# A change to a kernel

A Trainium2 kernel in raw Bass. Each change is traced through the code before it is run; then its result is given, and at the end why.

## The inputs

From the reference program:

~~~python
D_MODEL = 1024
BATCH = 1
SEQ = 256
DEPTH = 2
CTX_LEN = 256
GRID_W = 64
GLA_HEADS = 4
GLA_KEY = D_MODEL // 2
GLA_VAL = D_MODEL
GLA_DK = GLA_KEY // GLA_HEADS
GLA_DV = GLA_VAL // GLA_HEADS
GLA_GATE_RANK = 16
GLA_TAU = 16.0
GLA_CHUNK = 64
MLA_HEADS = D_MODEL // 128
MLA_Q_RANK = 3 * D_MODEL // 8
MLA_KV_RANK = D_MODEL // 4
MLA_NOPE = 128
MLA_ROPE = 64
MLA_V = 128
MLA_SCALE = (MLA_NOPE + MLA_ROPE) ** -0.5
ROPE_F = MLA_ROPE // 4
ROPE_BASE = 10000.0
Q_BLOCK = 128
CONV_CH = D_MODEL
CONV_WIDTH = 31
D_FF = 128 * ((8 * D_MODEL // 3 + 127) // 128)
FFN_CONV_WIDTH = 3
DN_ALPHA = (2.0 * DEPTH) ** 0.25
DN_BETA = (8.0 * DEPTH) ** -0.25
NORM_EPS = 1e-6
IN_SPLITS = (GLA_KEY, GLA_KEY, GLA_VAL, GLA_VAL, GLA_GATE_RANK, GLA_GATE_RANK,
             MLA_Q_RANK, MLA_KV_RANK, MLA_ROPE, 2 * CONV_CH, 3 * D_MODEL)
N_IN = sum(IN_SPLITS)
N_MIXERS = 4
HEAD_DIM = 64
N_HEADS = D_MODEL // HEAD_DIM
ROT_DIM = HEAD_DIM // 4
ROPE_THETA = 500000.0
N_HEADS_DIL = 8
def setup_inputs(seed=0):
    out = dict(first_inputs(seed))
    for name, value in second_inputs(seed + 1).items():
        if name != "x":
            out[name + "_2"] = value
    return out
def setup_inputs(seed=0):
    import zlib
    import numpy as np
    out = dict(_drawn_inputs(seed))
    spreads = {}
    factors = {'ctx': 7.696,
     'c_ctx': 4.781,
     'b_ada': 5.178,
     'b_in': 8.0,
     'gla_wa_f': 8.0,
     'gla_ba_f': 8.0,
     'gla_wa_b': 8.0,
     'gla_ba_b': 8.0,
     'gla_norm_g': 8.0,
     'mla_q_norm': 8.0,
     'mla_kv_norm': 8.0,
     'mla_wuq': 8.0,
     'mla_wukv': 3.214,
     'mla_wo': 2.933,
     'conv_db': 8.0,
     'conv_ln_g': 8.0,
     'conv_ln_b': 8.0,
     'ffn_db': 8.0,
     'g_ple_2': 7.563}
    for name, (base, spread) in spreads.items():
        noise = np.random.default_rng([zlib.crc32(name.encode()), seed]).standard_normal(out[name].shape)
        drawn = base * np.exp(spread * noise) if base else spread * noise
        out[name] = __import__('jax').numpy.asarray(drawn.astype(out[name].dtype))
    for name, factor in factors.items():
        out[name] = (out[name] * factor).astype(out[name].dtype)
    return out
~~~

## The kernel

This version passes the check below. Parts that the changes do not touch are left out, as marked.

~~~python
import math
from contextlib import ExitStack
import numpy as np
import concourse.bass as bass
from concourse import mybir
F32 = mybir.dt.float32
F32R = mybir.dt.float32r
U8 = mybir.dt.uint8
I32 = mybir.dt.int32
ALU = mybir.AluOpType
ACT = mybir.ActivationFunctionType
AX = mybir.AxisListType.X
P = 128
D = 1024
KD = D // P
# ... lines 16 to 18 left out
RING = 3
# ... lines 20 to 36 left out
C_Q, C_K, C_V, C_R, C_GR, C_CQ, C_CKV, C_KR, C_CA, C_CG, C_BG = (
    0, 512, 1024, 2048, 3072, 3104, 3488, 3744, 3808, 4832, 5856)
def shape_constants():
    i = np.arange(P)
    cols, at = ([], []), {}
    def add(name, m, late=0):
# ... lines 43 to 49 left out
        half = (r // 16) % 2
# ... lines 51 to 68 left out
    for s in LEVELS:
        same = (i[:, None] // (2 * s)) == (i[None, :] // (2 * s))
        late = (i // s) % 2 == 1
# ... lines 72 to 107 left out
class Plan:
# ... lines 109 to 114 left out
        self.first, self.count, self.chunk0 = {}, {}, {}
        self.units, self.unit_at, self.split_after = [], {}, {}
# ... lines 117 to 121 left out
        self.first[name], self.count[name] = len(self.tile_at), n
# ... lines 123 to 134 left out
    def gemm(self, name, chunks, split=lambda i: False, after=lambda j: None, done=0, total=0):
        if not done:
            self.reserve(name, total or sum(ends for _, ends in chunks))
            self.chunk0[name] = len(self.chunk_at)
        t = self.first[name] + done
        for i, (loads, ends) in enumerate(chunks):
            c = len(self.loads)
            if split(i):
                for j in range(ends):
                    self.unit_at[t + j] = len(self.units)
                    self.units.append((t + j, c, j))
                self.split_after[c] = len(self.units)
            self.loads.append(loads)
            self.chunk_at.append(None)
            for j in range(ends):
                self.place(t)
                t += 1
                if j == ends - 1:
                    self.chunk_at[c] = self.signals["gemm"]
                after(j)
            if not ends:
                self.signals["gemm"] += 1
                self.chunk_at[c] = self.signals["gemm"]
# ... lines 158 to 160 left out
        self.chunk0[name], t = len(self.chunk_at), self.first[name]
# ... lines 162 to 180 left out
    def last(self, name):
        return self.first[name] + self.count[name] - 1
def build(nc, a, consts, late_consts, masks, const_at, out):
    W = a
# ... lines 185 to 197 left out
    groups, where, r0 = [], {}, 0
    for name, ap in rows:
        where[name] = r0
        n, did = ap.shape[0], 0
        while did < n:
            k = min(n - did, P - r0 % P)
            groups.append((name, did, k, r0))
            did, r0 = did + k, r0 + k
# ... lines 206 to 216 left out
    TD, t_at = area(td_at, ("tmp_dve", [P, 4, 512]))
    UP, s_at = area(t_at, ("ffn_up", [P, 4, 2, SEQ + 2]))
    WA, BV, _ = area(t_at, ("gate_w", [P, 1024]), ("v_bias", [P, D]))
    SS, _ = area(t_at, ("gla_state", [P, 2, 4, DV]))
    PB, PT, _ = area(t_at, ("probs", [P, 2, 512]), ("probs_t", [P, 2, 512]))
# ... lines 222 to 227 left out
    Q, K, CF, CB, AT, E, _ = area(
        s_at, ("gla_q", [P, 4, 512]), ("gla_k", [P, 4, 512]), ("gla_cf", [P, 4, 512]), ("gla_cb", [P, 4, 512]),
        ("gla_att", [P, 2, 4, SEQ]), ("gla_e", [P, 2, 4, SEQ]))
    KT, _ = area(s_at + 4 * 8192, ("gla_kt", [P, 2, 2, 512]))
    CV, SQC, _ = area(base + KD * 4096, ("conv_out", [P, KD, 512]), ("conv_sq", [P, KD, 512]))
# ... lines 233 to 236 left out
    QN, KN, KR, VM, _ = area(s_at, ("mla_qn", [P, MH, 512]), ("mla_kn", [P, MH, 512]), ("mla_kr", [P, 512]),
                             ("mla_v", [P, 4, D]))
    QR = [QRT[:, i, :] for i in range(4)]
    CQ, _ = area(s_at, ("latents", [P, 5, 512]))
    CQS, _ = area(s_at + KD * 2048, ("latent_squares", [P, 5, 512]))
    SQB, _ = area(b_at, ("squares_b", [P, KD, 512]))
    SQG, _ = area(g_at, ("squares_g", [P, KD, 512]))
    H2N, LOS, _ = area(s_at, ("ffn_h_split", [P, FT1, 512], F32R), ("ffn_lo_s", [P, 3, 512], F32R))
# ... lines 245 to 248 left out
    MXH, MXL, _ = area(base, ("mix_a_hi", [P, KD, 512], F32R), ("mix_a_lo", [P, KD, 512], F32R))
    COH, GLO, _ = area(b_at, ("conv_hi", [P, KD, 512], F32R), ("merged_lo", [P, KD, 512], F32R))
    COL, _ = area(base + KD * 4096, ("conv_lo", [P, KD, 512], F32R))
    KH, _ = area(s_at + 32768, ("keys_a_hi", [P, KD, 512], F32R))
    KL, _ = area(base + KD * 4096, ("keys_a_lo", [P, KD, 512], F32R))
    WH1, WL1, _ = area(b_at, ("weights_hi_more", [P, 2, KD, P], F32R), ("weights_lo_more", [P, 2, KD, P], F32R))
    MOL, MOH, _ = area(s_at, ("mla_out_lo", [P, KD, 512], F32R), ("mla_out_hi", [P, KD, 512], F32R))
    XD = nc.dram_tensor("x_kept", (P, KD * 512), F32).ap()
    def weight_slot(name, hi_at, lo_at):
        return [area(at, (f"{name}_{part}", [P, KD, P], F32R))[0][:, :, :]
                for part, at in (("hi", hi_at), ("lo", lo_at))]
    SLOTS = {0: (WH[:, 0, :, :], WL[:, 0, :, :]), 1: (WH[:, 1, :, :], WL[:, 1, :, :]),
             12: (WH1[:, 0, :, :], WL1[:, 0, :, :]), 13: (WH1[:, 1, :, :], WL1[:, 1, :, :])}
    for name, slot_no, hi_at, lo_at in (
            ("conv_gate_w0", 3, s_at + 34816, s_at + 38912), ("conv_gate_w1", 4, s_at + 43008, s_at + 47104),
            ("branch_w0", 6, base + 57344, base + 61440), ("branch_w1", 7, td_at + 4096, td_at - 8192),
# ... lines 265 to 270 stand in the diff
        ("ple_t", [P, 2, SEQ]), ("ple_rows", [P, 2, SEQ]), ("b2_cos", [P, SEQ]), ("b2_sin", [P, SEQ]))
    HN, _ = area(s_at, ("ff_h", [P, 16, 512], F32R))
    Y, SQ2, _ = area(g_at, ("b2_y", [P, KD, SEQ]), ("b2_sq", [P, KD, SEQ]))
# ... lines 274 to 277 left out
    XS, _ = area(t_at, ("stick_arg", [P, 2, 2, 384]))
    PD, _ = area(t_at, ("dil_probs", [P, 2, 768]))
# ... lines 280 to 285 left out
    def hidden_lo(m):
        if m < 16:
            return LOB[:, m, :]
# ... lines 289 to 295 stand in the diff
            v = u - late
            return 3 + v if v < 2 else 6 + v % 2 if v < 32 else 9 + v % 2
        if u < branch:
            return 3 + u - first
        if u < mix_out:
            return 6 + (u - branch) % 2
        if u < up:
            return 8 if (u - mix_out) % 2 == 0 else 6
        i = u - up
# ... lines 305 to 310 stand in the diff
        t = pl.units[u][0]
        for l in range(2):
            v = pl.first[f"v{l}"]
# ... lines 314 to 316 left out
    def unit_before(u):
        s = unit_slot(u)
        return max((v for v in range(u) if unit_slot(v) in OVERLAP.get(s, (s,))), default=None)
    def unit_parts(u):
        return SLOTS[unit_slot(u)]
# ... lines 322 to 327 left out
    def mix_halves(l, m):
        return (AN[:, m, SEQ:512], AN[:, m, 0:SEQ]) if l else (MXH[:, m, :], MXL[:, m, :])
# ... lines 330 to 335 left out
    def low_on_pool(v):
        first = pl.narrow_first["sqk"]
        return v >= first + 4 and v % 2 == 1
# ... lines 339 to 341 left out
    def cn(name, n0=0, n=None):
        late, c0, w = const_at[name]
        return (C2 if late else CN)[:, c0 + n0:c0 + (w if n is None else n0 + n)]
    def vec(name, m=0, n=1):
        return VEC[:, where[name] + m:where[name] + m + n]
    pl = Plan()
    def cols_chunk(w, c0, n=256):
        kt = w.shape[0] // P
        return [((0, kt, n), w.rearrange("(t p) n -> p t n", p=P)[:, :, c0:c0 + n])]
    def cols_phase(name, w, c0, n, split=True):
        ch = []
        for c in range(0, n, 256):
            k = min(256, n - c)
            ch.append((cols_chunk(w, c0 + c, k), k // P))
        pl.gemm(name, ch, lambda i: split)
    def value_phase(name, w, c0s, ends=2, split=True):
        pl.gemm(name, [(cols_chunk(w, c0), ends) for c0 in c0s], lambda i: split)
# ... lines 359 to 365 stand in the diff
        w = W["w_ada"][l].rearrange("(t p) n -> p t n", p=P)[:, :, b * 512:(b + 1) * 512]
        pl.gemm(f"ada{l}.{b}" if h else f"ada{l}.{b}.0", [([((0, 4, 512), w[:, 4 * h:4 * h + 4, :])], h)])
    ada_late = [(0, b) for b in range(4, 12)] + [(1, b) for b in range(12)]
# ... lines 369 to 395 left out
    for l in range(2):
        win = W["w_in"][l]
# ... lines 398 to 407 left out
    def gla_tiles(l):
        pl.on("side", *mixer_side)
        for c0 in sets[l]:
            pl.tiles(f"ga{l}.{c0}.qk", 2)
            for i, (s, d) in enumerate(steps):
# ... lines 413 to 415 left out
    def window_tiles(l):
        win = W["w_in"][l].rearrange("(t p) n -> p t n", p=P)
        for items in window[l]:
            for what, *of in items:
# ... lines 420 to 422 left out
                elif what == "a":
                    m = of[0]
                    pl.gemm(f"conv{l}.{m}", [([(("pair", j), win[:, :, c + m * P:c + (m + 1) * P])
                                               for j, c in enumerate((C_CA, C_CG))], 2)])
# ... lines 427 to 442 left out
    for l in range(2):
        win = W["w_in"][l]
        pl.on("gemm", *range(BANKS))
        cols_phase(f"gr{l}", win, C_GR, P, False)
        pl.gemm(f"k{l}", [(cols_chunk(win, C_K), 2)], lambda i: l == 0, total=4)
        pl.tiles(f"z{l}", 8)
        pl.gemm(f"k{l}", [(cols_chunk(win, C_K + 256), 2)], lambda i: True, done=2)
        cols_phase(f"q{l}", win, C_Q, 512)
        value_phase(f"v{l}", win, range(C_V, C_V + D, 256), 2)
        pl.tiles(f"kt{l}", 4)
        pl.tiles(f"st{l}", 4)
        gla_tiles(l)
# ... lines 455 to 467 stand in the diff
        pl.tiles(f"cln{l}", 2)
        pl.on("gemm", *mixer_gemm[l])
        branch_phase(f"co{l}", W["conv_wo"][l], win, C_BG + 2 * D, (0,))
# ... lines 471 to 481 left out
        branch_phase(f"co{l}", W["conv_wo"][l], win, C_BG + 2 * D, range(1, KD))
        branch_phase(f"mo{l}", W["mla_wo"][l], win, C_BG + D, (0, 2, 4, 6, 1, 3, 5, 7))
        pl.on("gemm", *range(BANKS))
        cols_phase(f"wout{l}", W["w_out"][l], 0, D)
        pl.tiles(f"ln1_{l}", 2)
        ch = []
        for c in range(0, FF1, 256):
            ch += [(cols_chunk(W["ffn_wup"][l], c), 2), (cols_chunk(W["ffn_wup"][l], FF1 + c), 2)]
# ... lines 490 to 497 left out
    for l in range(2):
        pl.on("side", 7)
        pl.tiles(f"mpre{l}", 1)
        if l == 0:
            pl.on("gemm", *range(7))
            ws = W["w_in_sb_2"][0]
            pl.narrow_gemm("sqk", [(cols_chunk(ws, c), (1, 1)) for c in range(0, 2 * D, 256)], "cols")
            pl.narrow_gemm("sv", [(cols_chunk(ws, c), (0, 1)) for c in range(2 * D, 3 * D, 256)], "rows")
# ... lines 506 to 550 left out
        wo = W["w_ff_out_2"][l].rearrange("(t p) n -> p t n", p=P)
# ... lines 552 to 567 left out
    pe_done = {"gemm": nc.alloc_semaphore("pe_done"), "side": nc.alloc_semaphore("side_done")}
    bank_free = [nc.alloc_semaphore(f"bank_free{b}") for b in range(BANKS)]
    ring_in = [nc.alloc_semaphore(f"ring_in{s}") for s in range(RING)]
    events = {}
    def ev(name):
        if name not in events:
            events[name] = nc.alloc_semaphore(name)
        return events[name]
    def done(t):
        strand, count = pl.tile_at[t]
        return pe_done[strand], count
    def made(t):
        return pe_done[pl.tile_at[t][0]], 1
# ... lines 581 to 584 left out
    def bank(t, n0=0, n1=512):
        return PS[:, pl.tile_bank[t], n0:n1]
# ... lines 587 to 613 left out
    F, N = pl.first, pl.count
# ... lines 615 to 617 left out
    def gate_tile(name, m):
        return F[f"{name}.{m // 2 * 2}"] + m % 2
# ... lines 620 to 639 left out
    def _(sp):
        for i, c in enumerate((a["c"][0], a["c_ctx"])):
            sp.dma_start(CT[:, i, :], c.rearrange("(t p) -> p t", p=P), allow_slow_non_contiguous=True).then_inc(ev("c_in"), 16)
        def small_loads(n):
# ... lines 644 to 650 left out
            for l in range(2):
                if n == pl.chunk0[f"gr{l}"]:
                    if l:
                        sp.wait_ge(*done(pl.last("down0")))
                    sp.dma_start(BV[:, :], a["b_in"][l, C_V:C_V + D].partition_broadcast(P))\
                        .then_inc(ev("v_bias_in"), 16)
            if n == pl.chunk0["sqk"] + RING:
                sp.wait_ge(*done(pl.last("ln2_1")))
# ... lines 659 to 667 left out
        for n, loads in enumerate(pl.loads):
            small_loads(n)
            if n >= RING:
                if n - RING in pl.split_after:
                    sp.wait_ge(ev("w_lo"), pl.split_after[n - RING])
# ... lines 673 to 675 left out
                else:
                    sp.wait_ge(pe_done["gemm"], pl.chunk_at[n - RING])
            for spec, src in loads:
                sp.dma_start(part(n, spec), src).then_inc(ring_in[n % RING], 16)
# ... lines 680 to 690 left out
        half = (kt + 1) // 2
# ... lines 692 to 701 left out
    def _(pool):
# ... lines 703 to 719 left out
        pool.dma_start(XD, X[:, :, :].rearrange("p k n -> p (k n)")).then_inc(ev("x_saved"), 16)
        pool.wait_ge(ev("x_saved"), 16)
        pool.wait_ge(*done(pl.last("mo0.6")))
        pool.dma_start(X[:, :, :].rearrange("p k n -> p (k n)"), XD).then_inc(ev("x_back"), 16)
        pool.wait_ge(*done(pl.last("down0")))
        pool.memset(WA[0:96, :], 0.0).then_inc(ev("zeroed"), 1)
        gate_weights(1)
        for v in range(len(pl.narrow)):
            if low_on_pool(v):
                _, w, kn = narrow_weights(v)
                pool.wait_ge(ev("narrow_hi"), v + 1)
                pool.tensor_tensor(NL[:, v % 4, 0:kn, :], w, NH[:, v % 4, 0:kn, :].bitcast(F32),
                                   ALU.subtract).then_inc(ev("narrow_lo_pool"), 1)
    @block.tensor
    def _(pe):
        def start_tile(t):
            if pl.tile_use[t] > 1:
                pe.wait_ge(bank_free[pl.tile_bank[t]], pl.tile_use[t] - 1)
        def arrived(n):
            pe.wait_ge(ring_in[n % RING], ring_count[n])
        def parts(t, n, ready, tokens=None):
# ... lines 741 to 744 left out
            for tok in range(tokens or 1):
                for k in range(KD):
                    if ready:
                        ready(k)
                    for w, x in ((wh, AH), (wh, AL), (wl, AH)):
                        first, last = k == 0 and w is wh and x is AH, k == KD - 1 and w is wl
# ... lines 751 to 756 left out
        def product3(t, l, halves, ready=None, n=None):
            u = pl.unit_at[t]
            pe.wait_ge(ev("w_lo"), u + 1)
            start_tile(t)
            wh, wl = unit_parts(u)
            out = bank(t, 0, n or toks(l))
            for k in range(KD):
                if ready:
                    ready(k)
                hi, lo = halves(l, k)
                pe.matmul(out, wh[:, k, :], hi, start=k == 0, stop=False)
                pe.matmul(out, wh[:, k, :], lo, start=False, stop=False)
                mm = pe.matmul(out, wl[:, k, :], hi, start=False, stop=k == KD - 1)
            mm.then_inc(*made(t))
# ... lines 771 to 786 left out
        def branch_split(name, l, halves, event, chosen):
            for half in chosen:
                for j in range(2):
# ... lines 790 to 793 left out
                    else:
                        product3(t, l, mix_halves, (lambda k: pe.wait_ge(ev("mix_lo"), KD * l + k + 1))
# ... lines 796 to 803 left out
        def cols_a(name, n, skip=0):
            if F[name] not in pl.unit_at:
                cols(name, KD, AF, n, skip=skip)
                return
            for t in range(F[name] + skip, F[name] + N[name]):
                parts(t, n, None)
# ... lines 810 to 839 left out
        def cols(name, kt, opnd, n, ready=None, after=lambda i: None, skip=0):
            c, t, seen = pl.chunk0[name] + skip // 2, F[name] + skip, 0
            while t <= pl.last(name):
                arrived(c)
                spec = pl.loads[c][0][0]
                tiles = 1 if spec[0] == "half" else spec[2] // P
                w = part(c, (0, kt, tiles * P))
                for j in range(tiles):
# ... lines 848 to 854 left out
                    seen = 1
# ... lines 856 to 882 left out
        def squares(t):
            ready = counter("squares", KD)
# ... lines 885 to 894 left out
        def narrow_cols(name, ready=None, add=None, idle=0):
# ... lines 896 to 943 left out
        def narrow_down(l, ready):
            for m in range(KD):
# ... lines 946 to 948 left out
                for j in range(4):
                    v = pl.narrow_first[f"down{l}"] + 4 * m + j
                    pe.wait_ge(*low_made(v))
                    for i in range(narrow_weights(v)[2]):
                        if m == 0:
                            ready(k)
                        first, last = k == 0, k == FT1 - 1
                        if l:
                            mm = thrice(bank(t, 0, SEQ), v, i, H2N[:, k, :], first, last)
                        else:
                            wh, wl = NH[:, v % 4, i, :], NL[:, v % 4, i, :]
                            pe.matmul(bank(t), wh, H2N[:, k, :], start=first, stop=False)
                            pe.matmul(bank(t), wh, hidden_lo(k), start=False, stop=False)
                            mm = pe.matmul(bank(t), wl, H2N[:, k, :], start=False, stop=last)
                        k += 1
                    mm.then_inc(*made(t))
        def narrow_deep(name, half, ready, add=None):
            for m in range(KD):
# ... lines 967 to 969 left out
                for j in range(2):
                    v = pl.narrow_first[f"{name}.{half}"] + 2 * m + j
                    pe.wait_ge(*low_made(v))
                    for k in range(KD):
                        if m == 0:
                            ready(KD * j + k)
# ... lines 976 to 979 left out
            if add:
                add(KD - 1)
        def branch(name, opnd, n, ready, halves=range(KD)):
# ... lines 983 to 998 stand in the diff
        def run(gen):
            for _ in gen:
                pass
# ... lines 1002 to 1007 left out
        def last_added(t, n, sq):
            for i, (src, event) in enumerate(((X, "resid_sum"), (sq, "resid_sq"))):
# ... lines 1010 to 1015 left out
        def sums(t, src, m0, m1, n, ready):
            start_tile(t)
            for m in range(m0, m1):
                ready(m)
                mm = pe.matmul(bank(t, 0, n), cn("ones"), src[:, m, 0:n], start=m == m0, stop=m == m1 - 1)
            mm.then_inc(*made(t))
        def turn(t, pairs):
            start_tile(t)
            for i, src in enumerate(pairs):
# ... lines 1025 to 1040 left out
        def ada(l, b, h):
            c, t = pl.chunk0[f"ada{l}.{b}" if h else f"ada{l}.{b}.0"], F[f"ada{l}.{b}"]
# ... lines 1043 to 1178 left out
        for l in range(2):
            n = toks(l)
            first_tiles(512, a_ready(), (f"gr{l}", 1), *([(f"k{l}", 2)] if l else []), idle=5 * l)
            if l == 0:
                for m in range(2):
                    product3(F["k0"] + m, 0, key_halves, None if m else lambda k: pe.wait_ge(ev("keys_lo"), k + 1), 512)
# ... lines 1185 to 1193 left out
            for m in range(2, 4):
                product3(F[f"k{l}"] + m, l, key_halves, n=512)
            for m in range(4):
                product3(F[f"q{l}"] + m, l, query_halves)
# ... lines 1198 to 1221 left out
            for n_step, _ in enumerate(gla(l)):
                for what, *of in window[l][n_step]:
                    if what == "ada":
                        ada_slot()
                    else:
                        m, half = of[0], what == "g"
                        t = F[f"conv{l}.{m}"] + half
                        arrived(pl.chunk0[f"conv{l}.{m}"])
                        start_tile(t)
                        w = part(pl.chunk0[f"conv{l}.{m}"], ("pair", half))
                        for k in range(KD):
                            mm = pe.matmul(bank(t, 0, n), w[:, k, :], AF[:, k, 0:n], start=k == 0, stop=k == KD - 1)
# ... lines 1234 to 1253 stand in the diff
            t = F[f"krr{l}"]
            start_tile(t)
            pe.wait_ge(*freed(F[f"kr{l}"]))
# ... lines 1257 to 1260 left out
            c, t = pl.chunk0[f"uq{l}"], F[f"uq{l}"]
            for hp in range(4):
                arrived(c)
# ... lines 1264 to 1278 left out
            c, t = pl.chunk0[f"ukv{l}"], F[f"ukv{l}"]
            arrived(c)
# ... lines 1281 to 1287 left out
            arrived(c + 1)
# ... lines 1289 to 1465 left out
    def _(act):
        def op(dst, src, f, inc, **kw):
            act.activation(dst, src, f, **kw).then_inc(*inc)
# ... lines 1469 to 1482 left out
        n_split = [0]
        def split(u):
            assert n_split[0] == u
            n_split[0] += 1
            c, w = unit(u)
            act.wait_ge(ring_in[c % RING], ring_count[c])
            if unit_before(u) is not None:
                act.wait_ge(*done(unit_last(unit_before(u))))
            op(unit_parts(u)[0], w, ACT.Copy, (ev("w_hi"), 1))
        def product(t):
            if t in pl.unit_at:
                u = pl.unit_at[t]
                while n_split[0] <= u:
                    split(n_split[0])
            act.wait_ge(*done(t))
        n_narrow = [0]
        def narrow(u, more=3):
            while n_narrow[0] <= u + more and narrow_near(n_narrow[0], u):
# ... lines 1501 to 1503 left out
                act.wait_ge(ring_in[c % RING], ring_count[c])
                if v >= 4:
                    act.wait_ge(pe_done["gemm"], pl.narrow_done[v - 4])
                op(NH[:, v % 4, 0:kn, :], w, ACT.Copy, (ev("narrow_hi"), 1))
        def square(m):
            op(SQ2[:, m, :], X[:, m, 0:SEQ], ACT.Square, (ev("squares"), 1))
        def high(g, m):
            op(AN[:, m, 0:SEQ], X[:, m, 0:SEQ], ACT.Copy, (ev("n_hi"), 1), scale=vec(g, m))
        def operand2(k, g, t, x_made, squared=0):
            act.wait_ge(*done(pl.last(a_before[k])))
# ... lines 1514 to 1517 left out
                    square(m)
            deviation2(RS, t)
        def deviation2(x, t):
# ... lines 1521 to 1526 stand in the diff
                split(v)
        def modulated(dst, m, n_segs):
            for s in range(n_segs):
# ... lines 1530 to 1533 left out
        def operand(k, l, what, n_segs):
            def one(m):
                if m == 0:
                    act.wait_ge(*done(pl.last(a_before[k])))
                modulated(AF[:, m, :], m, n_segs).then_inc(ev("operand_a"), 1)
            return one
        def operand_split(l):
            hi = AN[:, :, 0:SEQ] if l else AH
            def one(m):
                if m == 0:
                    act.wait_ge(*done(pl.last(a_before[2 * l + 1])))
# ... lines 1545 to 1548 left out
                op(hi[:, m, :], TD[:, m % 2, 0:toks(l)], ACT.Copy, (ev("a_hi"), 1))
            return one
        def gates(name, l, off, n, keep=False):
            for m in range(KD):
                t = gate_tile(name, m)
# ... lines 1554 to 1653 left out
        def gla(l):
# ... lines 1655 to 1675 left out
            for n_step in range(n_steps):
# ... lines 1677 to 1694 left out
                if i == 15 and c0 == 0:
                    for d, cum in enumerate((CF, CB)):
                        act.wait_ge(*done(pl.last(f"ga{l}.{c0}.{12 + d}")))
# ... lines 1698 to 1714 left out
        for l in range(2):
            n = toks(l)
            if l == 0:
                act.wait_ge(*done(pl.last("vec")))
            else:
                act.wait_ge(*done(pl.last("down0")))
            act.wait_ge(ev("gate_w_in"), 96 * (l + 1))
            if l:
                act.wait_ge(*done(pl.last("ln2_0")))
            else:
                act.wait_ge(*done(pl.last("xin")))
            op(GW[0:96, :], WA[0:96, :], ACT.Copy, (ev("gate_w_hi"), 1))
            for m in range(KD):
                act.wait_ge(ev("operand_a"), KD * 2 * l + m + 1)
                op(KH[:, m, :], AF[:, m, :], ACT.Copy, (ev("keys_hi"), 1))
            if l == 0:
                split(n_split[0])
                split(n_split[0])
# ... lines 1733 to 1737 left out
            split(n_split[0])
            split(n_split[0])
            log_table()
            for m in range(8):
                if m in z_splits(l):
                    split(n_split[0])
# ... lines 1744 to 1753 left out
            while n_split[0] <= pl.unit_at[pl.last(f"v{l}")]:
                split(n_split[0])
# ... lines 1756 to 1759 left out
            for i in range(4):
                t = F[f"kt{l}"] + i
                act.wait_ge(*done(t))
                op(KT[:, i // 2, i % 2, :], bank(t), ACT.Copy, free(t))
            act.wait_ge(*freed(pl.last(f"v{l}")))
            for i in range(4):
                t = F[f"st{l}"] + i
                act.wait_ge(*done(t))
                op(SS[:, i // 2, 2 * (i % 2):2 * (i % 2) + 2, :], bank(t).rearrange("p (h e) -> p h e", h=2),
                   ACT.Copy, free(t))
            for n_step, _ in enumerate(gla(l)):
                for what, *of in due(l, n_step):
                    gla_item(l, what, of)
# ... lines 1773 to 1780 stand in the diff
                if m >= 2:
                    act.wait_ge(*freed(F[f"r{l}.{m // 2 - 1}"] + m % 2))
                act.activation(TA[:, m % 2, 0:n], bank(t, 0, n), ACT.Sigmoid,
                               bias=vec(f"br{l}", m)).then_inc(ev("r_sig"), 1)
                if l == 0:
# ... lines 1786 to 1803 stand in the diff
                act.activation(CQ[:, m, 0:nn], bank(t, 0, nn), ACT.Identity, bias=b)
                op(CQS[:, m, 0:nn], bank(t, 0, nn), ACT.Square, free(t), bias=b)
            for m in range(3):
# ... lines 1807 to 1813 left out
            if l:
                act.wait_ge(*done(F["kr1"]))
                for m in range(KD):
                    op(mix_halves(l, m)[0], AF[:, m, 0:n], ACT.Copy, (ev("mix_hi"), 1))
            split(n_split[0])
            split(n_split[0])
# ... lines 1820 to 1829 left out
            def conv_high(m):
                act.wait_ge(ev("conv_ready"), KD * l + m + 1)
                op(conv_halves(l, m)[0], CV[:, m, 0:n], ACT.Copy, (ev("conv_hi"), 1))
            for i in range(12):
# ... lines 1834 to 1837 left out
                op(dst, bank(t, 0, n), ACT.Copy, free(t))
# ... lines 1839 to 1842 left out
            for i in range(16):
# ... lines 1844 to 1846 left out
                op(dst, bank(t), ACT.Copy, free(t))
# ... lines 1848 to 1863 left out
            def filler(name, q):
                if name == "mo":
                    if q == 0:
                        act.wait_ge(*done(pl.last(f"co{l}.7")))
# ... lines 1868 to 1989 left out
        for l in range(2):
            def updated(m):
                act.wait_ge(ev("resid2"), resid2[0] + m + 1)
            if l == 0:
# ... lines 1994 to 2003 left out
                def trunk(m):
                    if m == 0:
                        act.wait_ge(*done(pl.last(a_before[4])))
                        act.wait_ge(*freed(pl.last("ln2_1")))
# ... lines 2008 to 2123 left out
            if l == 0:
                updated(6)
                square(6)
                act.wait_ge(*done(pl.last(a_before[7])))
# ... lines 2128 to 2139 left out
    def _(dve):
# ... lines 2141 to 2145 left out
        tt, stt, ts = dve.tensor_tensor, dve.scalar_tensor_tensor, dve.tensor_scalar
# ... lines 2147 to 2168 left out
        def moments(t, n, spare=1, ahead=lambda: None):
# ... lines 2170 to 2175 left out
            stt(rs, bank(t + 1, 0, n), 1.0 / D, squared, ALU.mult, ALU.subtract).then_inc(*free(t + 1))
            dve.wait_ge(*freed(t + 1))
            root(rs, ahead)
        def merge(name, n, first, kept=False):
            for m in range(KD):
                t = value_tile(name, m)
                dve.wait_ge(*done(t))
                dve.wait_ge(*freed(gate_tile(name, m)))
                dst = G if first else TD
                d = m if first else 0
                gate = CV[:, m, 0:n] if kept else TA[:, 2 + m % 2, 0:n]
                tt(dst[:, d, 0:n], bank(t, 0, n), gate, ALU.mult).then_inc(*free(t))
# ... lines 2188 to 2194 left out
        def narrow(u, more=3):
            while n_narrow[0] <= u + more and narrow_near(n_narrow[0], u):
# ... lines 2197 to 2202 left out
                tt(NL[:, v % 4, 0:kn, :], w, NH[:, v % 4, 0:kn, :].bitcast(F32), ALU.subtract).then_inc(ev("narrow_lo"), 1)
        n_low = [0]
        def lows(u):
            while n_low[0] <= min(u, len(pl.units) - 1):
                v = n_low[0]
                n_low[0] += 1
                hi, lo = unit_parts(v)
                dve.wait_ge(ev("w_hi"), v + 1)
                tt(lo, unit(v)[1], hi.bitcast(F32), ALU.subtract).then_inc(ev("w_lo"), 1)
# ... lines 2212 to 2316 left out
        for l in range(2):
# ... lines 2318 to 2321 left out
            def gate_weights():
                dve.wait_ge(ev("gate_w_hi"), l + 1)
                tt(GW[32:64, :], WA[32:64, :], GW[32:64, :].bitcast(F32), ALU.subtract).then_inc(ev("gate_w_lo"), 1)
            if l:
                gate_weights()
            for m in range(KD):
# ... lines 2328 to 2330 left out
                tt(KL[:, m, :], AF[:, m, :], KH[:, m, :].bitcast(F32), ALU.subtract).then_inc(ev("keys_lo"), 1)
            t = F[f"gr{l}"]
            dve.wait_ge(ev("gate_rank_hi"), 2 * (l + 1))
            stt(GRP[64:96, :], bank(t)[0:32, :], VEC[0:32, where[f"bgr{l}"]:where[f"bgr{l}"] + 1],
                GRP[0:32, :].bitcast(F32), ALU.add, ALU.subtract).then_inc(*free(t))
# ... lines 2336 to 2350 left out
            for m in range(8):
# ... lines 2352 to 2366 left out
                else:
# ... lines 2368 to 2370 left out
                    stt(cum[:, SEQ:512], TD[:, 0, SEQ:512], TD[:, 1, 1:2], cum[:, SEQ:512], ALU.add,
                        ALU.subtract).then_inc(*free(t))
# ... lines 2373 to 2391 left out
            for d, (cum, at_) in enumerate(((CF, 511), (CB, SEQ))):
                tt(E[:, d, :, :], cum[:, :, at_:at_ + 1].broadcast_to([P, 4, SEQ]), cum[:, :, SEQ:512],
                   ALU.subtract).then_inc(ev("state_diff"), 1)
# ... lines 2395 to 2399 left out
            if l:
                dve.wait_ge(*done(pl.last("up0")))
# ... lines 2402 to 2428 left out
            todo, ready = taps(), [0]
# ... lines 2430 to 2442 left out
            def diff(n_step):
                c0, (s, d) = sets[l][n_step // 16], STEPS[n_step % 16]
                if n_step >= 4:
                    dve.wait_ge(*done(pl.last(f"ga{l}.{sets[l][(n_step - 4) // 16]}.{(n_step - 4) % 16}")))
                elif n_step < 2:
# ... lines 2448 to 2452 left out
                tt(e[:, :, :, queries], cum[:, :, :, queries], mid, ALU.subtract)
                tt(e[:, :, :, keys], mid, cum[:, :, :, keys], ALU.subtract).then_inc(ev("level_diff"), 1)
# ... lines 2455 to 2480 left out
            def normed(c0, g):
                n_dev[0] += 1
                dve.wait_ge(ev("gla_deviation"), n_dev[0])
                rs = TA[:, 2 * g, :]
                for j in range(2):
                    h = 2 * g + j
# ... lines 2487 to 2493 stand in the diff
                c0, i = sets[l][n_step // 16], n_step % 16
                if i >= 2:
                    pick(c0, i - 2)
                apply(n_step)
                fill(per_step)
# ... lines 2499 to 2504 left out
                for what, *of in due(l, n_step, 3):
                    if what == "g":
                        conv_in(*of)
                    elif what == "ada":
# ... lines 2509 to 2521 left out
            fill(2 * per_step)
            variance(0)
            normed(0, 0)
# ... lines 2525 to 2531 stand in the diff
                dve.wait_ge(*freed(t))
                if m == 0:
                    dve.wait_ge(ev("gla_normed"), 2 * (3 if l else 2))
                stt(B[:, m, 0:n], TD[:, 0, 0:n], vec(f"gn{l}", m), B[:, m, 0:n], ALU.mult,
                    ALU.mult).then_inc(ev("operand_b"), 1)
                dve.wait_ge(ev("operand_b"), 13 * l + m + 1)
                if l == 0:
                    ada_slot(m % 2)
# ... lines 2540 to 2556 stand in the diff
            lows(n_low[0] + 1)
            ts(KR[:, :], bank(t), vec(f"bkr{l}"), None, ALU.add).then_inc(*free(t))
            for i, (m0, m1, nn, name) in enumerate(((0, 3, n, "qn"), (3, 5, 512, "kvn"))):
                rms(F[f"cs{l}"] + i, nn, P * (m1 - m0), TD[:, 0, 0:nn])
                for m in range(m0, m1):
                    stt(B[:, m, 0:nn], CQ[:, m, 0:nn], vec(f"{name}{l}", m - m0), TD[:, 0, 0:nn], ALU.mult,
# ... lines 2563 to 2565 left out
            for m in range(KD):
                own(tt(CV[:, m, 0:n], CV[:, m, 0:n], TD[:, 2, 0:n], ALU.subtract))
# ... lines 2568 to 2577 left out
            for m in range(KD):
                hi, lo = conv_halves(l, m)
                dve.wait_ge(ev("conv_hi"), KD * l + m + 1)
                tt(lo, CV[:, m, 0:n], hi.bitcast(F32), ALU.subtract).then_inc(ev("conv_lo"), 1)
                if m == 5:
                    lows(n_low[0] + 1)
# ... lines 2584 to 2596 left out
            def mla_low(h):
                hi, lo = mla_halves(l, h)
                dve.wait_ge(ev("mla_hi"), KD * l + h + 1)
                tt(lo, (B if l else QN)[:, h, 0:n], hi.bitcast(F32), ALU.subtract).then_inc(ev("mla_lo"), 1)
# ... lines 2601 to 2635 left out
            def out_low(m):
                hi, lo = out_halves(l, m)
                dve.wait_ge(ev("out_hi"), KD * l + m + 1)
                tt(lo, G[:, m, 0:n], hi.bitcast(F32), ALU.subtract).then_inc(ev("out_lo"), 1)
# ... lines 2640 to 2668 left out
            def hidden_low(m):
                dve.wait_ge(ev("ffn_hi"), FT1 * l + m + 1)
                tt(H2N[:, m, SEQ:512] if l else hidden_lo(m), TD[:, 2 * (m % 2) + 1, 0:n],
                   H2N[:, m, 0:n].bitcast(F32), ALU.subtract).then_inc(ev("ffn_h"), 1)
# ... lines 2673 to 2690 left out
            def gated(m, convs):
                gate, value = gate_and_value(m)
# ... lines 2693 to 2746 left out
        def operand2(g, m):
            n_operand[0] += 1
            dve.wait_ge(ev("n_hi"), n_operand[0])
            stt(AN[:, m, SEQ:512], X[:, m, 0:SEQ], vec(g, m), AN[:, m, 0:SEQ].bitcast(F32), ALU.mult,
                ALU.subtract).then_inc(ev("operand_a"), 1)
# ... lines 2752 to 2764 left out
        for l in range(2):
# ... lines 2766 to 2774 left out
            if l == 0:
# ... lines 2776 to 2812 left out
                def argument(p):
# ... lines 2814 to 2818 left out
                    tt(x, ZS[:, p % 2, :, :], banks(t, 384), ALU.subtract).then_inc(*free(t))
                    dve.wait_ge(*freed(t))
                    ts(x, x, 0.0, None, ALU.min).then_inc(ev("stick_arg"), 1)
                def outputs(p):
                    t = F[f"so{p}"]
                    dve.wait_ge(*done(t))
                    if p == 0:
                        dve.wait_ge(*done(pl.last("wout1")))
# ... lines 2827 to 2888 left out
            for h in range(2):
                def low_half(m):
                    dve.wait_ge(ev("ff_hi"), FT2 * l + 16 * h + m + 1)
                    tt(HN[:, m, SEQ:512], TD[:, 2 + m % 2, 0:SEQ], HN[:, m, 0:SEQ].bitcast(F32),
                       ALU.subtract).then_inc(ev("ff_h"), 1)
# ... lines 2894 to 2945 left out
def kernel(**inputs):
# ... lines 2947 to 2951 left out
    early, late, masks, const_at = shape_constants()
# ... lines 2953 to 2962 left out
~~~

## The check

Each version is built for the chip and then run in the instruction-level simulator with its race detector on. The run must end, and the outputs must be finite and agree with the reference within bounds. A version can fail by a data race, a semaphore race, a deadlock, NaN or inf, wrong values, a read of memory that it has not written, or a refusal by the build. The simulator fills memory that was never written with NaN and refuses most reads of bytes that still belong to an earlier tile. The race detector takes semaphore waits and drains, with what follows from them, as order. Queue order serves between TensorE's matmuls and transposes, except in the row-tile case below; on another engine it does not order a compute instruction's write after an earlier compute instruction's read, whatever the distance. It also counts as data races, when nothing orders them, two engines on one PSUM bank and 32-partition quadrant, reads included; two matmuls from different row tiles of one tiling mode into one bank and quadrant; and two Pool instructions in which different Q7 cores both read or both write the same 16 partitions, the cores being counted from each operand's start partition. A wait on an engine's compute instruction covers its earlier compute instructions. Most reads of SBUF or PSUM bytes last written under another tensor's name are refused, padding included.

## Change 1, to the kernel above

~~~diff
--- before.py
+++ after.py
@@ -265,6 +265,8 @@
             ("mix_out_w", 8, base + 49152, base + 53248), ("up_w0", 9, s_at + 24576, s_at + 28672),
             ("up_w1", 10, s_at + 32768, s_at + 36864), ("up_w2", 11, s_at + 40960, s_at + 45056)):
         SLOTS[slot_no] = weight_slot(name, hi_at, lo_at)
+    for slot_no, hi_at, lo_at in ((16, s_at + 10240, s_at + 26624), (17, s_at + 30720, t_at)):
+        SLOTS[slot_no] = weight_slot(f"mix_w{slot_no - 16}", hi_at, lo_at)
     OVERLAP = {0: (0, 6, 8), 1: (1, 6, 8)}
     QK, V2, C2, PTK, P2, CS, SN, _ = area(
         s_at, ("b2_qk", [P, 24, SEQ]), ("b2_v", [P, 2, 1536]), ("late_consts", [P, late_consts.shape[1]]),
@@ -289,7 +291,10 @@
         return LOS[:, m - 16, :] if m < 19 else LOT[:, m - 19, :] if m < 21 else LOG[:, 0, :]
     def unit_slot(u):
         first, branch, mix_out, up, late = (pl.unit_at[pl.first[name]] for name in ("co0.0", "co0.1", "wout0", "up0", "co1.0"))
-        for l, end in enumerate((first, late)):
+        silu = mix_units()
+        if silu <= u < first:
+            return (3, 4, 16, 17)[(u - silu) % 4]
+        for l, end in enumerate((silu, late)):
             if key_units(l) <= u < end:
                 return (0, 1, 12, 13)[(u - key_units(l)) % 4]
         if u >= late:
@@ -305,6 +310,14 @@
         return 9 + i if i < 3 else (i - 3) % 2
     def z_splits(l):
         return (1, 2, 4, 5, 6, 7) if l else (3, 4, 5, 6, 7)
+    def mix_units():
+        return pl.unit_at[pl.first["r0.1"]]
+    def mix_reach(name, j=0):
+        t, c = pl.first[name] + j, pl.chunk0[name] + j // 2
+        ready = [v for v in range(mix_units(), pl.unit_at[pl.first["kr0"]] + 1) if pl.units[v][1] < c + RING]
+        seen = max((v for v in range(mix_units(), pl.unit_at[pl.first["kr0"]] + 1) if pl.units[v][0] < t),
+                   default=mix_units() - 1)
+        return min(seen + 4, max(ready, default=mix_units() - 1))
     def key_units(l):
         return pl.unit_at[pl.first[f"k{l}"] + 2 * l]
     def unit_last(u):
@@ -359,7 +372,7 @@
     def branch_phase(name, wo, win, c0, halves=range(KD)):
         for h in halves:
             pl.gemm(f"{name}.{h}", [(cols_chunk(wo if h % 2 else win, (0 if h % 2 else c0) + h // 2 * 256), 2)],
-                    split=lambda i: name[:2] != "wo",
+                    split=lambda i: name[:2] != "wo" or name == "wo0" and h % 2 == 0,
                     after=(lambda j: ada_slot(name[:2] == "wo" and j)) if name[2:] == "0" and (name != "co0" or h)
                     else lambda j: None)
     def ada_half(l, b, h):
@@ -455,13 +468,13 @@
         window_tiles(l)
         pl.on("gemm", *mixer_gemm[l])
         for j in range(4):
-            pl.gemm(f"r{l}.{j}", [(cols_chunk(win, C_R + 256 * j), 2)],
+            pl.gemm(f"r{l}.{j}", [(cols_chunk(win, C_R + 256 * j), 2)], lambda i: l == 0 and j > 0,
                     after=lambda j: None if l else ada_slot(j))
         branch_phase(f"wo{l}", W["gla_wo"][l], win, C_BG)
-        cols_phase(f"cq{l}", win, C_CQ, 384, False)
-        cols_phase(f"ckv{l}", win, C_CKV, 256, False)
+        cols_phase(f"cq{l}", win, C_CQ, 384, l == 0)
+        cols_phase(f"ckv{l}", win, C_CKV, 256, l == 0)
         kr = win.rearrange("(t p) n -> p t n", p=P)[:, :, C_KR:C_KR + 64]
-        pl.gemm(f"kr{l}", [([(("half", 0), kr), (("half", 1), kr)], 1)])
+        pl.gemm(f"kr{l}", [([(("half", 0), kr), (("half", 1), kr)], 1)], lambda i: l == 0)
         pl.on("side", *mixer_side)
         pl.tiles(f"cs{l}", 2)
         pl.tiles(f"krr{l}", 1)
@@ -983,16 +996,20 @@
             for half in halves:
                 gate = half % 2 == 0
                 c, t = pl.chunk0[f"{name}.{half}"], F[f"{name}.{half}"]
-                arrived(c)
+                if t not in pl.unit_at:
+                    arrived(c)
                 w = part(c, (0, KD, 256))
                 for j in range(2):
-                    start_tile(t + j)
-                    for k in range(KD):
-                        if half == 1 and j == 0:
-                            ready(k)
-                        mm = pe.matmul(bank(t + j, 0, n), w[:, k, j * P:(j + 1) * P],
-                                       (AF if gate else opnd)[:, k, 0:n], start=k == 0, stop=k == KD - 1)
-                    mm.then_inc(*made(t + j))
+                    if t in pl.unit_at:
+                        product3(t + j, 0, mix_halves)
+                    else:
+                        start_tile(t + j)
+                        for k in range(KD):
+                            if half == 1 and j == 0:
+                                ready(k)
+                            mm = pe.matmul(bank(t + j, 0, n), w[:, k, j * P:(j + 1) * P],
+                                           (AF if gate else opnd)[:, k, 0:n], start=k == 0, stop=k == KD - 1)
+                        mm.then_inc(*made(t + j))
                     if name[2:] == "0" and (name != "co0" or half):
                         ada_slot(name[:2] == "wo" and j)
                     yield
@@ -1234,20 +1251,27 @@
                         mm.then_inc(*made(t))
             for j in range(4):
                 c, t = pl.chunk0[f"r{l}.{j}"], F[f"r{l}.{j}"]
-                arrived(c)
+                if t not in pl.unit_at:
+                    arrived(c)
                 w = part(c, (0, KD, 256))
                 for j in range(2):
-                    start_tile(t + j)
-                    for k in range(KD):
-                        mm = pe.matmul(bank(t + j, 0, n), w[:, k, j * P:(j + 1) * P], AF[:, k, 0:n],
-                                       start=k == 0, stop=k == KD - 1)
-                    mm.then_inc(*made(t + j))
+                    if t + j in pl.unit_at:
+                        product3(t + j, 0, mix_halves, lambda k: pe.wait_ge(ev("mix_lo"), k + 1))
+                    else:
+                        start_tile(t + j)
+                        for k in range(KD):
+                            mm = pe.matmul(bank(t + j, 0, n), w[:, k, j * P:(j + 1) * P], AF[:, k, 0:n],
+                                           start=k == 0, stop=k == KD - 1)
+                        mm.then_inc(*made(t + j))
                     if l == 0:
                         ada_slot(j)
             run(branch(f"wo{l}", B, n, b_ready()))
-            cols_a(f"cq{l}", n)
-            cols_a(f"ckv{l}", 512)
-            cols_a(f"kr{l}", 512)
+            for name, nn in ((f"cq{l}", n), (f"ckv{l}", 512), (f"kr{l}", 512)):
+                if l:
+                    cols_a(name, nn)
+                else:
+                    for t in range(F[name], F[name] + N[name]):
+                        product3(t, 0, mix_halves)
             sums(F[f"cs{l}"], CQS, 0, 3, n, lambda m: pe.wait_ge(*freed(F[f"cq{l}"] + m)))
             sums(F[f"cs{l}"] + 1, CQS, 3, 5, 512, lambda m: pe.wait_ge(*freed(F[f"ckv{l}"] + m - 3)))
             run(conv_split(l, (0,)))
@@ -1521,6 +1545,9 @@
             act.wait_ge(*done(t))
             own(x, bank(t, 0, SEQ), ACT.Ln, scale=1.0 / D, bias=EPSC)
             op(x, x, ACT.Exp, free(t), scale=-0.5)
+        def splits(u):
+            while n_split[0] <= u:
+                split(n_split[0])
         def ahead(t):
             u, v = pl.unit_at[t], n_split[0]
             if v < len(pl.units) and unit_before(v) <= u and pl.units[v][1] < pl.units[u][1] + RING:
@@ -1773,8 +1800,16 @@
             for what, *of in due_late(l):
                 gla_item(l, what, of)
             deviation(l, 0)
+            if l == 0:
+                act.wait_ge(ev("x_saved"), 16)
+                for m in range(KD):
+                    op(MXH[:, m, :], AF[:, m, :], ACT.Copy, (ev("mix_hi"), 1))
+                act.wait_ge(*done(pl.last("st0")))
+                act.wait_ge(*done(pl.last("gs0.0")))
             for m in range(KD):
                 t = F[f"r{l}.{m // 2}"] + m % 2
+                if l == 0:
+                    splits(mix_reach(f"r0.{m // 2}", m % 2))
                 act.wait_ge(*done(t))
                 if m == 0:
                     act.wait_ge(ev("gla_normed"), 2 * (3 if l else 2))
@@ -1786,18 +1821,18 @@
                     ada_slot(m % 2)
             wo = gates(f"wo{l}", l, 0, n)
             for q in range(2 * KD):
+                if l == 0:
+                    splits(mix_reach(f"wo0.{q // 2}", q % 2))
                 if q % 4 < 2:
                     next(wo)
                 if l == 0:
-                    if q == 0:
-                        act.wait_ge(ev("x_saved"), 16)
-                    if q % 2:
-                        op(MXH[:, q // 2, :], AF[:, q // 2, :], ACT.Copy, (ev("mix_hi"), 1))
                     ada_slot(q % 2)
             def latent(m):
                 t = F[f"cq{l}"] + m if m < 3 else F[f"ckv{l}"] + m - 3
                 nn = n if m < 3 else 512
                 b = vec(f"bcq{l}", m) if m < 3 else vec(f"bckv{l}", m - 3)
+                if l == 0:
+                    splits(mix_reach(*(("cq0", m) if m < 3 else ("ckv0", m - 3))))
                 act.wait_ge(*done(t))
                 if m == 0:
                     act.wait_ge(*done(pl.last(f"gs{l}.0")))
@@ -2487,7 +2522,7 @@
                     o = B[:, 2 * h:2 * h + 2, c0:c0 + SEQ]
                     ins = tt(o, o, rs[:, j * SEQ:(j + 1) * SEQ].unsqueeze(1).broadcast_to([P, 2, SEQ]), ALU.mult)
                 ins.then_inc(ev("gla_normed"), 1)
-            per_step, per_silu, per_branch = ((3, 6, 7), (6, 5, 5))[l]
+            per_step, per_silu, per_branch = ((3, 4, 7), (6, 5, 5))[l]
             for n_step in range(3):
                 diff(n_step)
             for n_step in range(n_steps):
@@ -2525,7 +2560,13 @@
             normed(0, 1)
             for m in range(KD):
                 t = F[f"r{l}.{m // 2}"] + m % 2
+                if l == 0:
+                    lows(mix_reach(f"r0.{m // 2}", m % 2))
                 dve.wait_ge(*done(t))
+                if l == 0 and m == 1:
+                    for k in range(KD):
+                        dve.wait_ge(ev("mix_hi"), k + 1)
+                        tt(MXL[:, k, :], AF[:, k, :], MXH[:, k, :].bitcast(F32), ALU.subtract).then_inc(ev("mix_lo"), 1)
                 dve.wait_ge(ev("r_sig"), KD * l + m + 1)
                 stt(TD[:, 0, 0:n], bank(t, 0, n), vec(f"br{l}", m), TA[:, m % 2, 0:n], ALU.add,
                     ALU.mult).then_inc(*free(t))
@@ -2540,17 +2581,23 @@
                 fill(per_silu)
             wo = merge(f"wo{l}", n, True)
             for q in range(2 * KD):
+                if l == 0:
+                    lows(mix_reach(f"wo0.{q // 2}", q % 2))
                 if q % 4 >= 2:
                     next(wo)
                 if l == 0:
                     ada_slot(q % 2)
                 fill(per_branch)
+            if l == 0:
+                lows(mix_reach("cq0"))
             fill(TAPS * KD)
             totals(2, CV, n, lambda m: None)
+            if l == 0:
+                lows(pl.unit_at[F["kr0"]])
             totals(3, SQC, n, lambda m: dve.wait_ge(ev("conv_sq"), KD * l + m + 1))
             t = F[f"kr{l}"]
             dve.wait_ge(*done(t))
-            for m in range(KD):
+            for m in range(KD if l else 0):
                 hi, lo = mix_halves(l, m)
                 dve.wait_ge(ev("mix_hi"), KD * l + m + 1)
                 tt(lo, AF[:, m, 0:n], hi.bitcast(F32), ALU.subtract).then_inc(ev("mix_lo"), 1)
~~~

### Trace

**1. Hunks in order.**
- SLOTS 16 and 17: hi/lo at `s_at + 10240`/`s_at + 26624` and `s_at + 30720`/`t_at`, 8·128·4 = 4096 bytes each.
- `unit_slot`: units from `r0.1` up to `co0.0` cycle through 3, 4, 16, 17; the key range of layer 0 ends at `r0.1`.
- New `mix_units` and `mix_reach`.
- Plan: `r0.1..3`, even `wo0`, `cq0`, `ckv0`, `kr0` become split.
- PE: `branch`, the r loop and cq/ckv/kr use `product3` with MXH/MXL.
- Act: `splits`; MXH copies move before r; splits are added in the r, wo and latent loops.
- DVE: `lows` are added; MXL moves to m == 1; `per_silu` of layer 0 goes from 6 to 4; the layer 0 mix loop after kr is dropped.

**2. Unit numbers.** Let s be the first unit of `r0.1`. Then r0.1–3 are s..s+5, wo0.0 is s+6,7, wo0.2 s+8,9, wo0.4 s+10,11, wo0.6 s+12,13, cq0 s+14..16, ckv0 s+17,18, kr0 s+19, and co0.0 s+20,21. Slots: s→3, s+1→4, s+2→16, s+3→17. kr0 has 19 % 4 = 3, so slot 17. co0.0 takes `3 + u - first` = 3, 4, whose predecessors are s+16 and s+17; `unit_before` finds them because the same slot numbers are reused.

**3. Do the new slots hit live GLA data?** From `s_at`: Q 0–8192, K to 16384, CF to 24576, CB to 32768, AT to 40960, E to 49152. Slot 16 lies in K and CB, 17 in CB/AT and in `gla_state` at `t_at`, 3 and 4 in AT/E. Before the first new split Act runs `act.wait_ge(*done(pl.last("st0")))` and `act.wait_ge(*done(pl.last("gs0.0")))`. `gs0.0` belongs to the last set, c0 = 0, whose squares come after its attention, so PE reads of Q, K, AT and SS are covered, and the DVE and Act work feeding them follows from PE's waits. DVE writes lo only after `w_hi`, behind the same point. Could earlier code split s too soon? The printed earlier loop stops at `pl.unit_at[pl.last(f"v{l}")]`, which is s-1. The bodies of `gla` are left out.

**4. The latents.** CQ is 5·512·4 = 10240 bytes, so 0–10240; CQS is 16384–26624. Slot 16 hi is 10240–14336 and lo 26624–30720; 17 hi is 30720–34816; slot 3 starts at 34816. All disjoint.

**5. KR against slot 17.** KR is at 32768–34816, inside slot 17 hi. The DVE writes `ts(KR[:, :], bank(t), ...)` after `dve.wait_ge(*done(t))` with t = kr0. The last user of slot 17 is kr0 itself, so PE's reads are over. DVE's own read of that hi is also ordered: it increments `w_lo`, PE waits on it in `product3`, and kr0's completion returns to the DVE. QN (0–16384) and KN (16384–32768) are filled from uq/ukv products, later in PE order than ckv0 and kr0. PB/PT at `t_at` belong to the later attention. `gate_w` of layer 1 gets its memset after `down0`.

**6. MXH earlier.** MXH covers `base`..+16384, and X is saved through `x_saved`; Act waits `ev("x_saved"), 16` before the first copy. The wait moved with the writes. MXL occupies `base + 16384`..+32768; CV begins at `base + 32768`, so the unfinished taps do not write there. MXL is now written after `done` of r0.0's second tile, instead of after kr0. Any PE use of those bytes for keys, queries or values precedes that tile. The hidden declarations near `base` are not printed; no printed conflicting access is found.

**7. Counts.** `mix_hi` gets 8 from Act and DVE waits k+1 = 1..8; `mix_lo` gets 8 and PE waits 1..8 at r0.1. Layer 1 keeps `KD * l + m + 1`, 9..16: `range(KD if l else 0)` skips only layer 0 and Act's `if l:` copy is unchanged. co0 waits 1..8, already met. wo0 and cq0 need no further wait, as PE passed mix_lo 8.

**8. Deadlock at r.** At m = 0, `mix_reach("r0.0")` gives at most s+3, limited to chunks below c+3; if r0.1 lies further on because of ada chunks, it gives s-1 and nothing is split. At m = 1 the DVE waits r0.0's second tile, which is unsplit, then builds MXL from copies Act made before. At m = 2, reach includes r0.1's own chunk. Act's `split(s)` needs the ring slot of a chunk at most c-1, which PE or `w_lo` already releases. Act then waits r0.1; PE needs `w_lo`, which DVE supplies through `lows(mix_reach(...))` before its own `done` wait. No cycle.

**9. Middle trip, wo0.1 at q = 2.** seen = s+7, so reach is at most s+11. Splitting s+11 waits `done` of s+7, the second wo0.0 tile, whose low half DVE made at or before q = 1 (reach at q = 1 is bounded by s+10 and includes its own chunk). DVE's q = 2 merge waits wo0.1, which is unsplit; its ring slot awaits a chunk three back, already released. At q = 4 reach again includes s+8 and s+9.

**10. Last trips.** Before cq0: seen s+13 gives s+17, chunks c..c+2. DVE does `lows(mix_reach("cq0"))` = s+17, then the taps and `totals(2, ...)`. Act at m = 1 reaches s+18, at m = 2 s+19: chunk c+3 needs cq0's first chunk released by `w_lo` through s+15, already done. At m = 4 Act waits ckv0's second tile, unit s+18, hence DVE's `lows(pl.unit_at[F["kr0"]])`. That stands after `totals(2)` and ahead of `totals(3)`, whose `conv_sq` wait is on other work, so even a late Act square cannot hold back s+18. `totals` and `fill` bodies are left out; `totals(2)` is given an empty ready callback.

**11. Split counters afterwards.** n_split is s+20 after the latents, so the two `split(n_split[0])` take co0.0's units, and `lows(n_low[0] + 1)` takes s+20 and s+21. The counters agree.

**12. Ring reuse.** PE drops `arrived(c)` for split chunks; the order goes Act's `ring_in` wait, `w_hi`, DVE's `w_lo`, PE. SP refills after `split_after`, behind both readers, so no later load can satisfy an earlier Act wait on the same semaphore.

**13. Chunk widths.** cq0's third tile and kr0 are 128-column chunks, kr0 with two "half" loads. `unit(u)`, which selects the ring view, is left out. `cols` treats "half" as width 128, and `cols_a` already had a split path. The open risk stays here: a fixed 256 width would give wrong weights.

**14. Operands.** `product3` writes 512 fp32, one full bank, starting with `start=k == 0` at the first product, which the Trainium skill's PSUM page requires of an accumulation group. The slots are F32R and Act/DVE write them as existing slots are written. Banks and consumers of each tile are unchanged.

**15. Weighing.** No fault follows from a printed line. The riskiest new access is slot 17 against KR, closed by `dve.wait_ge(*done(t))` on kr0, the slot's last user. Next are the moved MXL write and the 128-wide split chunks, which rest on unprinted lines. The forecast is that the version passes.

Verdict before the run: it passes the check (chance of passing: 75 in 100).

### Result

The version passed the check. It also gave the right result on a Trainium2 chip.

## Why change 1 passed

A near version deadlocked:

~~~text
DeadlockException: Deadlock detected!
simulate(): machine quiescent with 6 timeline(s) still parked — deadlock:
  Core 0: PE waits for ACT, ACT waits for SP, SP waits for PE.
  Core 0: PE is stuck at I-3460 (EventSemaphore, just before kernel.py:1060): bank_free3 (Sem105) is 20 and must be >= 21. ACT I-19362 (Activation, kernel.py:1643) would add 1, but comes 14 instructions after I-19342, where ACT is stuck; 115 more instructions would add to it.
  Core 0: ACT is stuck at I-19342 (EventSemaphore, just before kernel.py:1486): ring_in2 (Sem112) is 288 and must be >= 304. SP I-271 (DMACopy, kernel.py:686) would add 16, but SP is stuck at it; 116 more instructions would add to it.
[cut]
~~~

From that version to this one (the hunks that bear on the fault; 4 others are left out):

~~~diff
--- before.py
+++ after.py
@@ -313,4 +313,10 @@
     def mix_units():
         return pl.unit_at[pl.first["r0.1"]]
+    def mix_reach(name, j=0):
+        t, c = pl.first[name] + j, pl.chunk0[name] + j // 2
+        ready = [v for v in range(mix_units(), pl.unit_at[pl.first["kr0"]] + 1) if pl.units[v][1] < c + RING]
+        seen = max((v for v in range(mix_units(), pl.unit_at[pl.first["kr0"]] + 1) if pl.units[v][0] < t),
+                   default=mix_units() - 1)
+        return min(seen + 4, max(ready, default=mix_units() - 1))
     def key_units(l):
         return pl.unit_at[pl.first[f"k{l}"] + 2 * l]
@@ -1804,5 +1810,5 @@
                 t = F[f"r{l}.{m // 2}"] + m % 2
                 if l == 0:
-                    splits(pl.unit_at[t] + 3 if m >= 2 else mix_units() + 1 + 2 * m)
+                    splits(mix_reach(f"r0.{m // 2}", m % 2))
                 act.wait_ge(*done(t))
                 if m == 0:
@@ -1816,7 +1822,7 @@
             wo = gates(f"wo{l}", l, 0, n)
             for q in range(2 * KD):
+                if l == 0:
+                    splits(mix_reach(f"wo0.{q // 2}", q % 2))
                 if q % 4 < 2:
-                    if l == 0:
-                        splits(pl.unit_at[gate_tile("wo0", q // 4 * 2 + q % 4)] + 3)
                     next(wo)
                 if l == 0:
~~~

The fragile place is how far ACT splits weights ahead. `split` waits `ring_in` for a unit's chunk, and SP refills a ring slot only after the chunk `RING` earlier is released. Layer 0 mixes split chunks with ada chunks and odd `wo0` chunks, which PE must consume itself, and PE needs banks that ACT frees later.

`ready = [v for v in range(...) if pl.units[v][1] < c + RING]` keeps the reach within chunk c+2. That needs at most chunk c-1, before the tile ACT is about to serve. `seen + 4` likewise never asks for a slot whose previous user is still ahead.

The near version used `splits(pl.unit_at[t] + 3 ...)` and `gate_tile(...)` plus 3, counting units and not chunks. Its message shows the loop: PE needs `bank_free3` 21, which ACT I-19362 would supply; ACT is parked 14 instructions earlier on `ring_in2` needing 304; SP I-271, the load adding 16, waits for PE. That ACT wait is likely the one in `split`. The message names no call site; r and wo are the sites whose changed lines are printed. The near version's latent line is not printed, so that site is not ruled out. The rule comes from the code; the message confirms it.

The trace in hindsight. The forecast was right. Steps 8 to 10 decided it: they bound the reach by the ring ("limited to chunks below c+3") and by the slot's previous user. Recounted: at q = 2 s+7 bounds the reach at s+11, as step 9 says, but `ready` cuts it to s+9 at most, since the wo0.4 chunk is c+3 or later, so s+11 is not split there; cq0 gives s+17, s+18, s+19; kr0 is s+19 in slot 17. The other numbers agree. Step 3 is incomplete where it puts slots 3 and 4 in AT/E: the low half of slot 4, 47104–51200, runs 2048 bytes past E, which ends at 49152. Step 15 ranked "slot 17 against KR" riskiest; the near run shows the ring reach was the sharper risk.

Steps 8 and 9 did not walk the ada chunks between products, whose slot bodies are left out. Steps 3, 6, 10 and 13 also lean on left-out lines (`gla`, declarations near `base`, `totals`, `unit`). The pass settles the 128-wide chunks, the MXL move and `totals(2)` for this build; the chip run gave the right result too.

To carry over. When one engine prepares ring-loaded weights ahead of the tiles it also drains, count the reach in ring chunks, including interleaved chunks that only the consumer releases. No load waited on may need the release of a chunk at or after the tile about to be served, unless that release needs nothing later from the waiting engine.
